# A change to a kernel

A Trainium2 kernel in raw Bass. Each change is traced through the code before it is run; then its result is given, and at the end why.

## The inputs

From the reference program:

~~~python
D_MODEL = 1024
BATCH = 1
SEQ = 128
DEPTH = 1
DEC_BATCH = 1
DEC_SEQ = 512
PAST_LEN = 128
GRID_W = 64
HR = 4
DK_R = 128
DV_R = 128
RET_CHUNK = 64
HG = 4
DK_G = 64
DV_G = 128
GATE_RANK = 16
GLA_TAU = 16.0
GLA_CHUNK = 16
MIX_W = HR * DV_R + HG * DV_G
IN_SIZES = (HR * DK_R, HR * DK_R, HR * DV_R, HR * DV_R,
            HG * DK_G, HG * DK_G, HG * DV_G, HG * DV_G,
            GATE_RANK, GATE_RANK)
IN_COLS = sum(IN_SIZES)
N_GROUPS = 4
EXPERTS_PER_GROUP = 8
N_EXPERTS = N_GROUPS * EXPERTS_PER_GROUP
TOP_K_INNER = 2
D_EXPERT = 256
ROPE_BASE = 10000.0
EPS = 1e-6
kernel_name = 'hybrid_retention_gla_hmoe_diffusion_step'
~~~

The reference program's inputs, by name, type and shape:

~~~text
x_prompt: float32 [1, 128, 1024]
x_sample: float32 [1, 512, 1024]
state_ret_fwd: float32 [1, 1, 4, 128, 128]
state_ret_bwd: float32 [1, 1, 4, 128, 128]
state_gla_fwd: float32 [1, 1, 4, 64, 128]
state_gla_bwd: float32 [1, 1, 4, 64, 128]
c: float32 [1, 1024]
c_ctx: float32 [1024]
w_ada: float32 [1, 1024, 6144]
b_ada: float32 [1, 6144]
norm1_w: float32 [1, 1024]
w_in: float32 [1, 1024, 3616]
ret_decay_fwd: float32 [1, 4]
ret_decay_bwd: float32 [1, 4]
ret_norm_w: float32 [1, 512]
gla_gate_w_fwd: float32 [1, 16, 256]
gla_gate_b_fwd: float32 [1, 256]
gla_gate_w_bwd: float32 [1, 16, 256]
gla_gate_b_bwd: float32 [1, 256]
gla_norm_w: float32 [1, 512]
w_out: float32 [1, 1024, 1024]
norm2_w: float32 [1, 1024]
router_group_w: float32 [1, 1024, 4]
router_group_b: float32 [1, 4]
router_expert_w: float32 [1, 1024, 32]
router_expert_b: float32 [1, 32]
expert_w_gate: float32 [1, 32, 1024, 256]
expert_w_up: float32 [1, 32, 1024, 256]
expert_w_down: float32 [1, 32, 256, 1024]
final_norm_w: float32 [1024]
~~~

## The kernel

This version passes the check below. Parts that the changes do not touch are left out, as marked.

~~~python
from contextlib import ExitStack
import concourse.bass as bass
from concourse import mybir
P = 128
D = 1024
KC = D // P
N_LAT = 512
N_CTX = 128
T = N_LAT + N_CTX
TILES = T // P
CTX = TILES - 1
LT = N_LAT // P
HEADS = 4
GLA_DK = 64
GRID_W = 64
RANK = 16
NE = 32
NG = 4
EPG = NE // NG
DE = 256
FC = DE // P
SLOTS = 64
MAX_OVER = 19
BLOCKS = NE + MAX_OVER
EPS = 1e-6
ITEM = 256
UNIT = KC * ITEM
RING = 4
STRIP = N_LAT + N_LAT - P
LEVELS = [64, 32, 16, 8, 4, 2, 1]
LEV_TILES = [(0, 2), (2, 4), (4, 5)]
IN_COLS = 3616
POOL_TILES = 1
IN_ITEMS = [("gq", 2048, 256), ("gk", 2304, 256), ("glr", 3584, 32),
# ... lines 35 to 37 left out
CARRY_AFTER = 12
LEVEL_AFTER = 4
C_IDENT, C_ROT, C_COS, C_SIN, C_MASK = 0, 128, 256, 768, 1280
C_ONES = C_MASK + 7 * P
C_TRI = C_ONES + P
C_IOTA = C_TRI + P
C_TOK = C_IOTA + 64 + 9
C_POS = C_TOK + TILES
C_ONE = C_POS + 2
C_END = C_ONE + 1
R_RELF, R_RELB, R_TF, R_TB = 0, STRIP, 2 * STRIP, 2 * STRIP + N_LAT
R_END = 2 * STRIP + 2 * N_LAT
# ... lines 50 to 52 left out
ALU = mybir.AluOpType
ACT = mybir.ActivationFunctionType
AX = mybir.AxisListType.X
class Steps:
    def __init__(self, sem, order):
        self.sem, self.order, self.n = sem, list(order), 0
    def done(self, ins, key):
        assert self.order[self.n] == key, (self.order[self.n], key)
        self.n += 1
        ins.then_inc(self.sem, 1)
    def wait(self, eng, key):
        eng.wait_ge(self.sem, self.order.index(key) + 1)
def rots_after(i, c):
    seq = [(i, c) for i in range(3, 7) for c in range(2)] + [(7, 0)]
    return seq[seq.index((i, c)) - 1] if (i, c) in seq[1:] else None
def rest_after(i):
    return [0, 1] if i == 0 else [i + 1]
def sums_after(i):
    return {0: [], 2: [], 3: rest_after(1), 4: rest_after(2) + rest_after(3)}.get(i, rest_after(i - 1))
def plan_loads():
    loads = [("ada", m, i) for m in range(2) for i in range(4)]
    for i in range(len(IN_ITEMS)):
        loads += [("in", i)] + [("rest", r) for r in rest_after(i)]
    return loads + [("out", n) for n in range(D // ITEM)]
# ... lines 77 to 79 left out
    for i, (name, _, w) in enumerate(IN_ITEMS):
# ... lines 81 to 105 left out
def plan_outputs():
    order = [("o", "g", "ctx"), ("rs", "ctx"), ("rkT",), ("o", "g", 0), ("rs", 0, 0), ("rs", 0, 1), ("T", "g", "ctx"),
             ("o", "g", 1), ("rs", 0, 2), ("rs", 0, 3), ("T", "g", 0), ("modT",),
             ("o", "g", 2), ("rst", 0), ("rst", 1), ("T", "g", 1),
             ("o", "g", 3), ("T", "g", 2), ("o", "r", "ctx")] + [("rs", 1, s) for s in range(LT)]
    order += [("T", "g", 3), ("o", "r", 0)]
    for h in range(1, HEADS):
        order += [("rs", h + 1, s) for s in range(LT) if h + 1 < HEADS] + [("T", "r", "ctx" if h == 1 else h - 2), ("o", "r", h)]
    order += [("T", "r", 2), ("T", "r", 3)]
    return [(job, job[1:] if job[0] in "oT" else None) for job in order]
BLOCKS_OUT = [block for job, block in plan_outputs() if job[0] == "o"]
def build(nc, inp, outs):
# ... lines 118 to 121 left out
    JOBS, LOADS = plan_banks(), plan_loads()
# ... lines 123 to 125 left out
    with ExitStack() as ctx:
        def sb(name, shape, dt=F32):
            return ctx.enter_context(nc.sbuf_tensor(name, shape, dt))
        def sem(name):
            return ctx.enter_context(nc.semaphore(name))
        mod_dram = nc.dram_tensor("mod_rows", (2, 6 * D), F32).ap()
        hn_dram = nc.dram_tensor("hn_rows", (T, D), F32).ap()
        ys_dram = nc.dram_tensor("expert_rows", (BLOCKS * SLOTS, D), F32).ap()
        W = sb("weights", [P, 6 * UNIT])
        X = sb("x_rows", [P, TILES, D])
        H = sb("h_cols", [P, KC * T])
        Q = sb("qkv_gates", [P, 3 * KC * T])
        G = sb("attention", [P, 5 * 4 * T])
        ident = sb("ident", [P, P])
        r_used = [0]
        def rs(*shape):
            n = 1
            for v in shape:
                n *= v
            ap = G[:, 5 * D + r_used[0]:5 * D + r_used[0] + n]
            r_used[0] += n
            return ap if len(shape) == 1 else ap.rearrange("p (a b) -> p a b", a=shape[0]) if len(shape) == 2 else \
                ap.rearrange("p (a b c) -> p a b c", a=shape[0], b=shape[1])
# ... lines 149 to 155 left out
        S = sb("small", [P, 1000])
        at = [0]
        def small(*shape):
            n = 1
            for v in shape:
                n *= v
            ap = S[:, at[0]:at[0] + n]
            at[0] += n
            if len(shape) == 2:
                ap = ap.rearrange("p (a b) -> p a b", a=shape[0])
            if len(shape) == 3:
                ap = ap.rearrange("p (a b c) -> p a b c", a=shape[0], b=shape[1])
            return ap
# ... lines 169 to 221 left out
        exb = [Q[:, 0:3 * UNIT], Q[:, 3 * UNIT:6 * UNIT], W[:, 0:3 * UNIT], W[:, 3 * UNIT:6 * UNIT]]
        exd = [v[:, 2 * UNIT:3 * UNIT].rearrange("p (j n) -> p j n", j=FC) for v in exb]
        xg = [H[0:SLOTS, n * D:(n + 1) * D] for n in range(4)]
        xte = [H[:, 4 * D + n * 512:4 * D + (n + 1) * 512].rearrange("p (k s) -> p k s", k=KC) for n in range(2)]
        exgu = [v[:, 0:2 * UNIT].rearrange("p (a k f) -> p a k f", a=2, k=KC) for v in exb]
        yb = [G[:, 3 * D + n * 512:3 * D + (n + 1) * 512] for n in range(2)]
        sil = [G[:, D + n * P:D + (n + 1) * P] for n in range(2)]
        hid = [G[:, D + (2 + n) * P:D + (3 + n) * P] for n in range(2)]
        hidT = [G[:, D + (4 + n) * P:D + (5 + n) * P].rearrange("p (j s) -> p j s", j=FC) for n in range(2)]
        yp = [[Q[:, (2 * t + k) * D:(2 * t + k + 1) * D] for k in range(2)] for t in range(TILES)]
        yo = [W[:, t * D:(t + 1) * D] for t in range(TILES)]
# ... lines 233 to 252 left out
        bank = [ctx.enter_context(nc.psum_tensor(f"bank{n}", [P, 512], F32)) for n in range(8)]
        mod_ps = bank[7]
        filled = [sem(f"bank{n}_filled") for n in range(NB1)]
        drained = [sem(f"bank{n}_drained") for n in range(NB1)]
        def where(job):
            n = job_at[job]
            return n % NB1, n // NB1
        def bk(job):
            return bank[where(job)[0]]
        def is_filled(eng, job):
            b, turn = where(job)
            eng.wait_ge(filled[b], turn + 1)
        def is_drained(eng, job):
            b, turn = where(job)
            eng.wait_ge(drained[b], turn + 1)
        def drains(ins, job):
            ins.then_inc(drained[where(job)[0]], 1)
# ... lines 270 to 283 left out
        NL = len(LEVELS)
# ... lines 285 to 366 left out
        def load_ready(eng, n):
            eng.wait_ge(landed[n % RING], 16 * (n // RING + 1))
# ... lines 369 to 372 left out
        sil_ready, hid_ready, y_filled = sem("silu_ready"), sem("hidden_ready"), sem("expert_done")
        hid_turned, hidT_ready, y_ready = sem("hidden_turned"), sem("hidden_turned_ready"), sem("expert_rows_ready")
        ys_written = [sem(f"expert_rows_written{n}") for n in range(2)]
        ov_gu_landed, ov_dn_landed = sem("overflow_gate_up_landed"), sem("overflow_down_landed")
# ... lines 377 to 391 left out
            def load_gate_up(e, b, s):
                sp.dma_start(exb[b][:, 0:UNIT], ewg_v[bass.ds(e * P, P), :]).then_inc(s, 16)
                sp.dma_start(exb[b][:, UNIT:2 * UNIT], ewu_v[bass.ds(e * P, P), :]).then_inc(s, 16)
            def load_down(e, b, s):
                sp.dma_start(exd[b], ewd_v[bass.ds(e, 1)].rearrange("e (j p) n -> p (e j) n", p=P)).then_inc(s, 16)
# ... lines 397 to 399 left out
            def mod_rows(m, dst):
                for cond in range(2):
                    sp.dma_start(dst[cond], mod_dram[cond:cond + 1, m * D:(m + 1) * D].partition_broadcast(P)).then_inc(s_bc, 16)
# ... lines 403 to 456 left out
        def _(pool):
            chain = [0]
            def link(ins):
                chain[0] += 1
                ins.then_inc(pool_chain, 1)
                pool.wait_ge(pool_chain, chain[0])
# ... lines 463 to 484 left out
            def root(ap, key, rkey):
                dve.wait(pool, key)
                pool_done(nc.gpsimd.tensor_tensor(ap, ap, power[:, 0:ap.shape[1]], ALU.pow), rkey)
# ... lines 488 to 491 left out
            def level_exponents(n):
# ... lines 493 to 496 left out
                shape = [P, 2, nb, h]
                ref = [v[0][:, :, :, 0, h - 1:h].to_broadcast(shape), v[1][:, :, :, 1, 0:1].to_broadcast(shape)]
                if n == 0:
                    dve.wait(pool, "cum")
# ... lines 501 to 507 left out
            for i, (name, _, w) in enumerate(IN_ITEMS):
# ... lines 509 to 514 left out
                if i == 7:
                    for half in range(2):
                        pool.dma_start(ys_dram[NE * SLOTS:, half * 512:(half + 1) * 512].rearrange("(b s) d -> s b d", s=SLOTS),
                                       zero.unsqueeze(1).to_broadcast([SLOTS, MAX_OVER, 512])).then_inc(s_zero, 16)
                if 7 <= i < 7 + HEADS:
                    h = i - 7
# ... lines 521 to 529 left out
                if i == CARRY_AFTER:
                    tb = [tot[:, 2 * d:2 * d + 2, :].unsqueeze(3).to_broadcast([P, 2, TILES, P]) for d in range(2)]
                    tv = [cum[:, d].rearrange("p g (t n) -> p g t n", n=P) for d in range(2)]
                    ov = [lx[:, a].rearrange("p g (t n) -> p g t n", n=P) for a in range(2)]
# ... lines 534 to 543 left out
            def scaled_queries(h):
                act.wait(pool, ("qtab", h))
                if h >= 1:
                    is_filled(pool, ("o", "r", h - 1))
                link(nc.gpsimd.tensor_tensor(qd[0], rqk[:, 0, h, 0:N_LAT], qtab[0], ALU.mult))
                pool_done(nc.gpsimd.tensor_tensor(qd[1], rqk[:, 0, h, 0:N_LAT], qtab[1], ALU.mult), ("qd", h))
# ... lines 550 to 556 left out
            def gather_block(col, b):
                nc.gpsimd.tensor_copy(idxc[b][:, :], idx[:, col]).then_inc(idxc_set, 1)
            def gather_rows(b, count):
                pool.wait_ge(idxc_set, count)
                pool.sem_inc(gathers_begun, 1)
                pool.indirect_dma_start(xg[b], None, hn_dram[:, :], bass.IndirectOffsetOnAxis(ap=idxc[b][:, :].bitcast(U32), axis=0)
                                        ).then_inc(xg_landed[b], 16)
# ... lines 564 to 602 left out
        def _(sc):
            chain = [0]
            def link(ins):
                chain[0] += 1
                ins.then_inc(act_chain, 1)
                sc.wait_ge(act_chain, chain[0])
            f = nc.scalar.activation
            for cond, v in enumerate((c_in[0], c_ctx)):
                sc.dma_start(cT[:, cond, :], v.rearrange("(p k) -> p k", k=KC)).then_inc(s_cond, 16)
            sc.dma_start(ident[:, :], consts[:, C_IDENT:C_IDENT + P]).then_inc(s_ident, 16)
            xs = x_sample.rearrange("a t d -> (a t) d")
            for t in range(TILES):
# ... lines 615 to 638 left out
            def query_tables(h):
                if h == 0:
                    dve.wait(sc, "qkB")
                else:
                    pool_s.wait(sc, ("qd", h - 1))
                link(f(qtab[0], tft[0], ACT.Exp, scale=lg[:, 0, h:h + 1]))
                act.done(f(qtab[1], tft[1], ACT.Exp, scale=lg[:, 1, h:h + 1]), ("qtab", h))
# ... lines 646 to 764 left out
            def turned_tokens(e, n, free):
                sc.wait_ge(xg_turned, e + 1)
                if free is not None:
                    sc.wait_ge(gu_filled, free)
                f(xte[n], bank[n][:, :].rearrange("p (k s) -> p k s", k=KC), ACT.Copy).then_inc(xte_ready, 1)
            def silu(e, n, free):
                sc.wait_ge(gu_filled, e + 1)
                if free is not None:
                    sc.wait_ge(hid_ready, free)
                f(sil[n], bank[2 + n][:, 0:P], ACT.Silu).then_inc(sil_ready, 1)
            def store_rows(e, n, row):
                sc.wait_ge(y_ready, e + 1)
                for half in range(2):
                    sc.dma_start(ys_dram[bass.ds(row, SLOTS), half * 512:(half + 1) * 512],
                                 yb[n][half * SLOTS:(half + 1) * SLOTS, :]).then_inc(ys_written[n], 16)
            def experts(it, first=False, last=False):
                for b in range(4):
                    e = 4 * it + b
                    if not (last and b == 3):
                        silu(e + 1, (b + 1) % 2, None if first and b == 0 else e)
                        turned_tokens(e + 2, b % 2, e + 1)
                    store_rows(e, b % 2, e * SLOTS)
# ... lines 787 to 791 left out
            turned_tokens(1, 1, None)
            experts(0, first=True)
            with sc.Fori(1, NE // 4 - 1) as it:
                experts(it)
            experts(NE // 4 - 1, last=True)
            dve.wait(sc, "dest")
            n_over = sc.value_load(over[0:1, 0:1], min_val=0, max_val=MAX_OVER)
# ... lines 799 to 814 left out
        def _(dv):
            chain = [0]
            def link(ins):
                chain[0] += 1
                ins.then_inc(dve_chain, 1)
                dv.wait_ge(dve_chain, chain[0])
            v = nc.vector
            def mean_square(out, total, n):
                return v.tensor_scalar(out, total, 1.0 / n, EPS, ALU.mult, ALU.add)
# ... lines 824 to 831 left out
            drains(v.tensor_tensor(mcol.rearrange("p (m a) k -> p m a k", m=2),
                                   bk(("mT",))[:, 0:32].rearrange("p (m k a) -> p m a k", m=2, a=2),
                                   bcol.unsqueeze(2).to_broadcast([P, 2, 2, KC]), ALU.add), ("mT",))
            is_drained(dv, ("mT",))
            dve.done(v.scalar_tensor_tensor(mcol[:, 2:4], mcol[:, 2:4], 1.0, n1col.unsqueeze(1).to_broadcast([P, 2, KC]),
                                            ALU.add, ALU.mult), "mcol")
            dve.wait(dv, "mcol")
# ... lines 839 to 851 left out
            def level_scores(n):
                for m, (t0, t1) in enumerate(LEV_TILES):
                    for a in range(2):
# ... lines 855 to 861 left out
                        else:
                            mask = masks[n - 1].bitcast(U32).unsqueeze(1).unsqueeze(1).to_broadcast([P, t1 - t0, 2, P])
                            if (m, a) == (0, 0):
                                is_drained(dv, ("lev", n - 1, 2, 1))
# ... lines 866 to 960 left out
            def pieces(b):
                return bk(("o", *b))[:, :].rearrange("p (a e) -> p a e", a=4)
            def centre(b):
                job, n = ("o", *b), BLOCKS_OUT.index(b)
                is_filled(dv, job)
                if n >= 2:
                    is_filled(dv, ("T", *BLOCKS_OUT[n - 2]))
                link(v.tensor_reduce(st1, pieces(b), AX, ALU.add))
                link(v.tensor_scalar(st1, st1, 1.0 / P, None, ALU.mult))
                dve.done(v.tensor_tensor(onorm[n % 2][:, :, :], pieces(b), st1.unsqueeze(2).to_broadcast([P, 4, P]), ALU.subtract),
                         ("cen", b))
                drains(v.memset(marks[:, n:n + 1], 0.0), job)
            def squares(b):
                act.wait(dv, ("sq", b))
                if BLOCKS_OUT.index(b):
                    dve.wait(dv, ("on", BLOCKS_OUT[BLOCKS_OUT.index(b) - 1]))
                link(v.tensor_reduce(st2, sq, AX, ALU.add))
                dve.done(mean_square(st2, st2, P), ("ms", b))
            def scaled(b):
                pool_s.wait(dv, ("rs", b))
                n = BLOCKS_OUT.index(b)
                o, roots = onorm[n % 2][:, :, :], st2.unsqueeze(2).to_broadcast([P, 4, P])
                if b[0] == "g":
                    if n >= 2:
                        is_filled(dv, ("T", *BLOCKS_OUT[n - 2]))
                    dve.done(v.tensor_tensor(o, pieces(b), roots, ALU.mult), ("on", b))
                    drains(v.memset(marks[:, n:n + 1], 0.0), ("o", *b))
                else:
                    dve.done(v.tensor_tensor(o, o, roots, ALU.mult), ("on", b))
# ... lines 990 to 1003 left out
            for job, b in plan_outputs():
                if job == ("o", "g", 0):
                    dv.wait_ge(mod_summed, 16)
                    dve.done(v.tensor_copy(modc, mod_ps[:, 0:64]), "modc")
                if job == ("modT",):
                    dv.wait_ge(s_mrow, 16 * 4)
# ... lines 1010 to 1031 left out
                elif job == ("rkT",):
                    is_filled(dv, job)
                    act.wait(dv, "wcol")
                    for d in range(2):
                        link(v.tensor_tensor(kdec[:, d], bk(job)[:, :].rearrange("p (h c) -> p h c", h=HEADS),
                                             wcol[:, d].unsqueeze(2).to_broadcast([P, HEADS, P]), ALU.mult))
                    drains(v.memset(st3[:, 1:2], 0.0), job)
                    dve.done(v.memset(st3[:, 2:3], 0.0), "kdec")
# ... lines 1040 to 1071 left out
                dve.done(v.tensor_tensor(o, mt[t % 2].rearrange("p (j k) -> p k j", k=KC),
                                         b2b[cond].rearrange("p (j k) -> p k j", k=KC), ALU.add), ("hn", t))
                if t >= 1:
                    job = ("lg", t - 1)
                    is_filled(dv, job)
                    drains(v.tensor_tensor(lgt[:, t - 1, :], bk(job)[:, 0:36], rbias, ALU.add), job)
            job = ("lg", CTX)
            is_filled(dv, job)
            drains(v.tensor_tensor(lgt[:, CTX, :], bk(job)[:, 0:36], rbias, ALU.add), job)
            is_drained(dv, job)
            def bc(ap, n):
                return ap.unsqueeze(2).to_broadcast([P, ap.shape[1], n])
            def iota(n, rows=TILES):
                return kiota[:, 0:n].unsqueeze(1).to_broadcast([P, rows, n])
            def first_max(x, n):
                m, eq, i = rs(TILES), rs(TILES, n), rs(TILES)
                link(v.tensor_reduce(m, x, AX, ALU.max))
                link(v.tensor_tensor(eq, x, bc(m, n), ALU.is_equal))
                link(v.scalar_tensor_tensor(eq, eq, -100.0, iota(n), ALU.mult, ALU.add))
                link(v.tensor_reduce(i, eq, AX, ALU.min))
                link(v.tensor_scalar(i, i, 100.0, None, ALU.add))
                link(v.tensor_tensor(eq, iota(n), bc(i, n), ALU.is_equal))
                return m, i, eq
            gl = lgt[:, :, 0:NG]
            gm, gi, g_hot = first_max(gl, NG)
            gd = rdiff[:, 0:TILES * NG].rearrange("p (t g) -> p t g", t=TILES)
            link(v.tensor_tensor(gd, gl, bc(gm, NG), ALU.subtract))
            em, es = rs(TILES, NG, EPG), rs(TILES, EPG)
            for t in range(TILES):
                ins = v.tensor_tensor(em[:, t], lgt[:, t, NG:].rearrange("p (g j) -> p g j", g=NG), bc(g_hot[:, t], EPG), ALU.mult)
            link(ins)
            for t in range(TILES):
                ins = v.tensor_reduce(es[:, t], em[:, t].rearrange("p g j -> p j g"), AX, ALU.add)
            link(ins)
            m1, i1, hot1 = first_max(es, EPG)
            es2 = rs(TILES, EPG)
            link(v.scalar_tensor_tensor(es2, hot1, -3.0e38, es, ALU.mult, ALU.add))
            m2, i2, _ = first_max(es2, EPG)
            dve.done(v.tensor_tensor(rdiff[:, TILES * NG:], m2, m1, ALU.subtract), "diffs")
            pk_e, hot = rs(2 * TILES), rs(2 * TILES, NE)
            for k, i in enumerate((i1, i2)):
                link(v.scalar_tensor_tensor(pk_e[:, k * TILES:(k + 1) * TILES], gi, float(EPG), i, ALU.mult, ALU.add))
            link(v.tensor_tensor(hot, iota(NE, 2 * TILES), bc(pk_e, NE), ALU.is_equal))
            dve.done(v.tensor_tensor(oo, hot[:, 0:TILES], hot[:, TILES:], ALU.add), "OO")
            job = ("pos",)
            is_filled(dv, job)
            place = rs(2 * TILES, NE)
            drains(v.tensor_copy(place, bk(job)[:, 0:2 * TILES * NE].rearrange("p (t e) -> p t e", e=NE)), job)
            is_drained(dv, job)
            for t in range(1, TILES):
                link(v.tensor_tensor(place[:, TILES + t], place[:, TILES + t], place[:, TILES + t - 1], ALU.add))
            link(v.tensor_tensor(place[:, 1:TILES], place[:, 1:TILES], place[:, TILES:2 * TILES - 1], ALU.add))
            count = place[:, 2 * TILES - 1]
            tmp = rs(2 * TILES, NE)
            for k in range(2):
                ks = slice(k * TILES, (k + 1) * TILES)
                link(v.tensor_tensor(tmp[:, ks], hot[:, ks], place[:, 0:TILES], ALU.mult))
            pk_p, q, slot = rs(2 * TILES), rs(2 * TILES), rs(2 * TILES)
            link(v.tensor_reduce(pk_p, tmp, AX, ALU.add))
            steps9 = kiota[:, 64:73]
            cmp9, n_ov, ov_end, ov_at = rs(NE, 9), rs(NE), rs(NE), rs(NE)
            link(v.tensor_tensor(cmp9, bc(count, 9), steps9.unsqueeze(1).to_broadcast([P, NE, 9]), ALU.is_gt))
            link(v.tensor_reduce(n_ov, cmp9, AX, ALU.add))
            link(v.tensor_tensor_scan(ov_end, kones[:, 0:NE], n_ov, 0.0, ALU.mult, ALU.add))
            link(v.tensor_tensor(ov_at, ov_end, n_ov, ALU.subtract))
            c2 = rs(2 * TILES, 9)
            link(v.tensor_tensor(c2, bc(pk_p, 9), steps9.unsqueeze(1).to_broadcast([P, 2 * TILES, 9]), ALU.is_ge))
            link(v.tensor_reduce(q, c2, AX, ALU.add))
            link(v.scalar_tensor_tensor(slot, q, -float(SLOTS), pk_p, ALU.mult, ALU.add))
            link(v.tensor_tensor(tmp, hot, ov_at.unsqueeze(1).to_broadcast([P, 2 * TILES, NE]), ALU.mult))
            va, blk, row = rs(2 * TILES), rs(2 * TILES), rs(2 * TILES)
            link(v.tensor_reduce(va, tmp, AX, ALU.add))
            link(v.tensor_tensor(va, va, q, ALU.add))
            link(v.scalar_tensor_tensor(va, va, float(NE - 1), pk_e, ALU.add, ALU.subtract))
            link(v.tensor_scalar(q, q, 1.0, None, ALU.min))
            link(v.tensor_tensor(va, va, q, ALU.mult))
            link(v.tensor_tensor(blk, va, pk_e, ALU.add))
            link(v.scalar_tensor_tensor(row, blk, float(SLOTS), slot, ALU.mult, ALU.add))
            link(v.tensor_tensor(oh_slot, iota(SLOTS, 2 * TILES), bc(slot, SLOTS), ALU.is_equal))
            link(v.tensor_tensor(oh_block, iota(BLOCKS, 2 * TILES), bc(blk, BLOCKS), ALU.is_equal))
            tok = kiota[:, C_TOK - C_IOTA:C_TOK - C_IOTA + TILES]
            for k in range(2):
                ks = slice(k * TILES, (k + 1) * TILES)
                ins = v.tensor_tensor(oh_block[:, ks], oh_block[:, ks], bc(tok, BLOCKS), ALU.mult)
            dve.done(ins, "onehots")
            job = ("idx",)
            is_filled(dv, job)
            drains(v.tensor_copy(idx[:, :], bk(job)[0:SLOTS, 0:BLOCKS]), job)
            is_drained(dv, job)
            dve.done(v.memset(st3[:, 3:4], 0.0), "idx")
            link(v.tensor_copy(dest[:, :], row))
            link(v.tensor_copy(over[0:1, 0:1], ov_end[0:1, NE - 1:NE]))
            cmpo, eob = rs(MAX_OVER, NE), rs(MAX_OVER)
            link(v.tensor_tensor(cmpo[0:1], ov_end[0:1].unsqueeze(1).to_broadcast([1, MAX_OVER, NE]),
                                 kiota[0:1, 0:MAX_OVER].unsqueeze(2).to_broadcast([1, MAX_OVER, NE]), ALU.is_le))
            link(v.tensor_reduce(eob[0:1], cmpo[0:1], AX, ALU.add))
            link(v.tensor_scalar(over[0:1, 1:], eob[0:1], float(NE - 1), None, ALU.min))
            act.wait(dv, "rexp")
            gs, p2 = rs(TILES), rdiff[:, TILES * NG:]
            link(v.tensor_reduce(gs, gd, AX, ALU.add))
            den = rs(TILES)
            link(v.tensor_scalar(den, p2, 1.0, None, ALU.add))
            link(v.tensor_tensor(den, den, gs, ALU.mult))
            link(v.reciprocal(pickw[:, 0, :], den))
            link(v.tensor_tensor(pickw[:, 1, :], pickw[:, 0, :], p2, ALU.mult))
            dve.done(v.memset(st3[:, 0:1], 0.0), "dest")
            def hidden(e, n, free):
                dv.wait_ge(sil_ready, e + 1)
                if free is not None:
                    dv.wait_ge(hid_turned, free)
                v.tensor_tensor(hid[n], sil[n], bank[2 + n][:, P:2 * P], ALU.mult).then_inc(hid_ready, 1)
            def hidden_columns(e, n, free):
                dv.wait_ge(hid_turned, e + 1)
                if free is not None:
                    dv.wait_ge(y_filled, free)
                v.tensor_copy(hidT[n], bank[6 + n][:, 0:P].rearrange("p (j s) -> p j s", j=FC)).then_inc(hidT_ready, 1)
            def expert_rows(e, n, written):
                dv.wait_ge(y_filled, e + 1)
                if written is not None:
                    dv.wait_ge(ys_written[n], written)
                v.tensor_copy(yb[n], bank[4 + n][:, :]).then_inc(y_ready, 1)
            def experts(it, first=False, last=False):
                for b in range(4):
                    e = 4 * it + b
                    if not (last and b == 3):
                        hidden(e + 1, (b + 1) % 2, None if first and b == 0 else e)
                    expert_rows(e, b % 2, None if first and b < 2 else 64 * it + 32 * (b // 2))
                    if not (last and b == 3):
                        hidden_columns(e + 1, (b + 1) % 2, None if first and b == 0 else e)
            for h in range(2):
                dv.wait_ge(s_hnw[h], 16 * (3 - h))
            hidden(0, 0, None)
            hidden_columns(0, 0, None)
            experts(0, first=True)
            with dv.Fori(1, NE // 4 - 1) as it:
                experts(it)
            experts(NE // 4 - 1, last=True)
            n_over = dv.value_load(over[0:1, 0:1], min_val=0, max_val=MAX_OVER)
            with dv.If(n_over > 0):
                with dv.Fori(0, n_over) as i:
                    hidden(NE + i, 0, NE + i)
                    hidden_columns(NE + i, 0, NE + i)
                    expert_rows(NE + i, 0, 32 * (NE // 2) + 32 * i)
            dv.wait_ge(s_fin, 16 * 3)
            def mean_squares(t):
                dv.wait_ge(ss3_ready, t + 1)
                mean_square(rstd[:, t:t + 1], ss[:, t:t + 1], D).then_inc(ms3_ready, 1)
            def final_rows(t):
                dv.wait_ge(rs3_ready, t + 1)
                v.scalar_tensor_tensor(yo[t], X[:, t, :], rstd[:, t:t + 1], fnb, ALU.mult, ALU.mult).then_inc(yo_ready, 1)
            for t in range(TILES):
                y1, y2 = yp[t]
                dv.wait_ge(yp_landed[t][1], 16)
                dv.wait_ge(y1_scaled, t + 1)
                link(v.scalar_tensor_tensor(y2, y2, pickw[:, 1, t:t + 1], y1, ALU.mult, ALU.add))
                link(v.tensor_tensor(y2, y2, g2b[int(t == CTX)], ALU.mult))
                v.tensor_tensor(X[:, t, :], X[:, t, :], y2, ALU.add).then_inc(x3_ready, 1)
                if t >= 1:
                    mean_squares(t - 1)
            mean_squares(CTX)
            for t in range(POOL_TILES, TILES):
                final_rows(t)
        @block.tensor
        def _(te):
            order = [0]
            def starts(job):
                assert JOBS[order[0]] == job, (JOBS[order[0]], job)
                order[0] += 1
                b, turn = where(job)
                if turn:
                    te.wait_ge(drained[b], turn)
                return bank[b]
            def fills(ins, job):
                ins.then_inc(filled[where(job)[0]], 1)
            mm, tr = nc.tensor.matmul, nc.tensor.transpose
            def keep_warm(n):
                for _ in range(n):
                    mm(mod_ps[:, :].rearrange("p (a c) -> p a c", a=4), ident[:, :], ident[:, :].unsqueeze(1).to_broadcast([P, 4, P]),
                       start=True, stop=True)
            act.wait(te, "cS")
            mr = [starts(("mr", n)) for n in range(4)]
            for m in range(2):
                for i in range(4):
                    te.wait_ge(landed[i], 16 * m + 16)
                    w = ring[i].rearrange("p (k c) -> p k c", k=2)
                    for half in range(2):
                        for kk in range(2):
                            ins = mm(mr[2 * m + half][0:2, :], cS[:, :, 2 * i + kk], w[:, kk, half * 512:(half + 1) * 512],
                                     start=(i == kk == 0), stop=(i == 3 and kk == 1))
                        if i == 3:
                            fills(ins, ("mr", 2 * m + half))
                    if i < 3:
                        ins.then_inc(ada_used, 1)
            def turn_modulations():
                for n in range(4):
                    is_drained(te, ("mr", n))
                ps = starts(("mT",))
                for m in range(2):
                    for k in range(KC):
                        o = 2 * (m * KC + k)
                        ins = tr(ps[:, o:o + 2], first_mod_rows[:, m * D + k:(m + 1) * D:KC], ident[0:2, 0:2])
                fills(ins, ("mT",))
            def other_modulations(r):
                dve.wait(te, ("acc", r))
                if r == 0:
                    pool_s.wait(te, "rs0")
                o = mod_ps[:, 0:64].rearrange("p (a n) -> p a n", a=2)
                for a in range(2):
                    for c in range(2):
                        ins = mm(o[:, a, 2 * r + c:2 * r + c + 1], macc[r % 2][:, a, c * P:(c + 1) * P], ones_c, start=True, stop=True)
                ins.then_inc(mod_summed, 1)
            te.wait_ge(s_ident, 32)
            act.wait(te, ("xn", CTX))
            for k in range(KC):
                ps = starts(("xT", k))
                for t in range(LT):
                    ins = tr(ps[:, t * P:(t + 1) * P], xn[:, t, k * P:(k + 1) * P], ident[:, :])
                fills(ins, ("xT", k))
                if k == 1:
                    turn_modulations()
            for half in range(2):
                ps = starts(("xTc", half))
                for k in range(4 * half, 4 * half + 4):
                    ins = tr(ps[:, (k % 4) * P:(k % 4 + 1) * P], xn[:, CTX, k * P:(k + 1) * P], ident[:, :])
                fills(ins, ("xTc", half))
            def rotate(i, c):
                job = ("rot", i, c)
                is_drained(te, ("p", i, c, "lat"))
                if (i, c) == (3, 0):
                    te.wait_ge(s_tail, 32)
                ps = starts(job)
                fills(mm(ps[:, :], rot_m, raw[(2 * (i - 3) + c) % 2], start=True, stop=True), job)
            dve.wait(te, "hT")
            for k in range(1, KC, 2):
                is_drained(te, ("xT", k))
            for i, (name, _, w) in enumerate(IN_ITEMS):
# ... lines 1308 to 1310 left out
                if name in ("gv", "rv"):
                    if rots_after(i, 0) is not None:
                        rotate(*rots_after(i, 0))
                    for t in range(TILES):
                        ps = starts(("v", i, t))
                        for k in range(KC):
                            ins = mm(ps[:, 0:ITEM], hT[:, k, t * P:(t + 1) * P], wt[:, k, :], start=(k == 0), stop=(k == KC - 1))
                        fills(ins, ("v", i, t))
                else:
                    for c in range(max(1, w // P)):
                        m = min(P, w)
                        for part, lo, hi in (("lat", 0, N_LAT), ("ctx", N_LAT, T)):
                            ps = starts(("p", i, c, part))
                            for k in range(KC):
                                ins = mm(ps[0:m, 0:hi - lo], wt[:, k, c * m:(c + 1) * m], hT[:, k, lo:hi],
                                         start=(k == 0), stop=(k == KC - 1))
                            fills(ins, ("p", i, c, part))
# ... lines 1328 to 1331 left out
                if name == "glr":
# ... lines 1333 to 1335 left out
                    for d in range(2):
                        for g in range(2):
                            for part, lo, hi in (("lat", 0, N_LAT), ("ctx", N_LAT, T)):
                                job = ("z", d, g, part)
                                ps = starts(job)
                                fills(mm(ps[:, 0:hi - lo], wgate[:, d, g * P:(g + 1) * P], glrT[:, lo:hi], start=True, stop=True), job)
                n = i - LEVEL_AFTER
                if 0 <= n <= NL:
                    dve.wait(te, ("lqk", n))
                    for m, (t0, t1) in enumerate(LEV_TILES):
                        for a in range(2):
# ... lines 1347 to 1349 left out
                            for t in range(t0, t1):
                                for g in range(2):
                                    tt, o = slice(t * P, (t + 1) * P), (2 * (t - t0) + g) * P
                                    keys = (lqk if n < NL else gqk)[pp, 1, g, tt]
                                    ins = mm(ps[:, o:o + P], keys, lqk[pp, 0, g, tt], start=True, stop=True)
                            fills(ins, job)
                if i == CARRY_AFTER + 1:
                    for d in range(2):
                        dve.wait(te, ("qkF", "qkB")[d])
                        for g in range(2):
                            job = ("kT", d, g)
                            ps = starts(job)
                            for n in range(4):
                                t = CTX if n == 0 else (n - 1, LT - n)[d]
                                ins = tr(ps[:, n * P:(n + 1) * P], (lqk, lx)[d][:, 1, g, t * P:(t + 1) * P], ident[:, :])
                            fills(ins, job)
                    for n in range(4):
                        for d in range(2):
# ... lines 1368 to 1373 left out
                            for h in range(HEADS):
                                g, a = h // 2, h % 2
                                ins = mm(ps[GLA_DK * a:GLA_DK * (a + 1), g * P:(g + 1) * P],
                                         kTok[:, 4 * d + n, g, GLA_DK * a:GLA_DK * (a + 1)],
                                         vv[:, t, 512 + h * P:512 + (h + 1) * P], start=True, stop=True)
                            fills(ins, job)
            for job, b in plan_outputs():
# ... lines 1381 to 1387 left out
                        is_drained(te, ("gu", d, 3))
                if job[0] == "T":
                    dve.wait(te, ("on", b))
                if job in (("rst", 0), ("rst", 1)):
                    dve.wait(te, "kdec")
                if job == ("o", "r", "ctx"):
                    dve.wait(te, "cmask")
                    te.wait_ge(s_rs0, 32)
                if job[0:2] == ("o", "r") and b[1] != "ctx":
                    dve.wait(te, ("rm", b[1]))
                    pool_s.wait(te, ("qd", b[1]))
                ps = starts(job)
                if job[0] == "T":
                    for a in range(4):
                        ins = tr(ps[:, a * P:(a + 1) * P], onorm[BLOCKS_OUT.index(b) % 2][:, a, :], ident[:, :])
                elif job == ("modT",):
                    ins = tr(ps[0:64, 0:P], modc, ident[:, :])
                elif job == ("o", "g", "ctx"):
                    for h in range(HEADS):
                        ins = mm(ps[:, h * P:(h + 1) * P], att[:, CTX, h, :], vv[:, CTX, 512 + h * P:512 + (h + 1) * P],
                                 start=True, stop=True)
                elif job[0:2] == ("o", "g"):
                    h = b[1]
                    g, pp = h // 2, slice(GLA_DK * (h % 2), GLA_DK * (h % 2 + 1))
                    for t in range(LT):
                        o, tt = ps[:, t * P:(t + 1) * P], slice(t * P, (t + 1) * P)
                        mm(o, att[:, t, h, :], vv[:, t, 512 + h * P:512 + (h + 1) * P], start=True, stop=False)
                        mm(o, lqk[pp, 0, g, tt], gst[pp, 0, t, g, :], start=False, stop=False)
                        ins = mm(o, lx[pp, 0, g, tt], gst[pp, 1, LT - 1 - t, g, :], start=False, stop=True)
                elif job == ("rs", "ctx"):
                    for h in range(HEADS):
                        ins = mm(ps[:, h * P:(h + 1) * P], rqk[:, 1, h, N_LAT:T], rqk[:, 0, h, N_LAT:T], start=True, stop=True)
                elif job == ("rkT",):
                    for h in range(HEADS):
                        ins = tr(ps[:, h * P:(h + 1) * P], rqk[:, 1, h, N_LAT:T], ident[:, :])
                elif job[0] == "rst":
                    for h in range(HEADS):
                        ins = mm(ps[:, h * P:(h + 1) * P], kdec[:, job[1], h, :], vv[:, CTX, h * P:(h + 1) * P], start=True, stop=True)
                elif job[0] == "rs":
                    _, h, s = job
                    ins = mm(ps[:, :], rqk[:, 1, h, s * P:(s + 1) * P], rqk[:, 0, h, 0:N_LAT], start=True, stop=True)
                elif job == ("o", "r", "ctx"):
                    for h in range(HEADS):
                        ins = mm(ps[:, h * P:(h + 1) * P], cmask[:, h, :], vv[:, CTX, h * P:(h + 1) * P], start=True, stop=True)
                else:
                    h = b[1]
                    for t in range(LT):
                        o, tt = ps[:, t * P:(t + 1) * P], slice(t * P, (t + 1) * P)
                        for s in range(LT):
                            mm(o, rmask[h][:, s, tt], vv[:, s, h * P:(h + 1) * P], start=(s == 0), stop=False)
                        for d in range(2):
                            ins = mm(o, qd[d][:, tt], rstate[:, d, h, :], start=False, stop=(d == 1))
                fills(ins, job)
            def router(t):
                dve.wait(te, ("hn", t))
                for half in range(2):
                    ps = starts(("hT", t, half))
                    for k in range(4 * half, 4 * half + 4):
                        ins = tr(ps[:, (k % 4) * P:(k % 4 + 1) * P], hn[t % 2][:, k * P:(k + 1) * P], ident[:, :])
                    fills(ins, ("hT", t, half))
                te.wait_ge(s_rt, 16 * 5)
                ps = starts(("lg", t))
                for half in range(2):
                    is_drained(te, ("hT", t, half))
                for k in range(KC):
                    ins = mm(ps[:, 0:36], hnT[:, k, :], rtw[:, k, :], start=(k == 0), stop=(k == KC - 1))
                fills(ins, ("lg", t))
            is_drained(te, ("T", "r", HEADS - 1))
            for t in range(TILES):
                for n in range(4):
                    ld = LOADS.index(("out", n))
                    load_ready(te, ld)
                    wt = ring[ld % RING].rearrange("p (k c) -> p k c", k=KC)
                    ps = starts(("mix", t, n))
                    for k in range(KC):
                        ins = mm(ps[:, 0:ITEM], hT[:, k, t * P:(t + 1) * P], wt[:, k, :], start=(k == 0), stop=(k == KC - 1))
                    fills(ins, ("mix", t, n))
                if t >= 1:
                    router(t - 1)
            keep_warm(3)
            router(CTX)
            keep_warm(8)
            dve.wait(te, "OO")
            ps = starts(("pos",))
            both = oo.rearrange("p t e -> p (t e)")
            mm(ps[:, 0:TILES * NE], ktri, both, start=True, stop=True)
            ins = mm(ps[:, TILES * NE:2 * TILES * NE], kones, both, start=True, stop=True)
            fills(ins, ("pos",))
            keep_warm(11)
            dve.wait(te, "onehots")
            ps = starts(("idx",))
            for n in range(2 * TILES):
                ins = mm(ps[0:SLOTS, 0:BLOCKS], oh_slot[:, n, :], oh_block[:, n, :], start=(n == 0), stop=(n == 2 * TILES - 1))
            fills(ins, ("idx",))
            assert order[0] == len(JOBS)
            for j in JOBS[-NB1:]:
                is_drained(te, j)
            keep_warm(4)
            def turn_tokens(e, n, b, gathered, free):
                te.wait_ge(xg_landed[b], gathered)
                if free is not None:
                    te.wait_ge(xte_ready, free)
                te.sem_inc(turns_begun, 1)
                for k in range(KC):
                    ins = tr(bank[n][:, k * SLOTS:(k + 1) * SLOTS], xg[b][:, k * P:(k + 1) * P], ident[0:SLOTS, 0:SLOTS])
                ins.then_inc(xg_turned, 1)
            def gate_up(e, n, b, free):
                te.wait_ge(xte_ready, e + 1)
                if free is not None:
                    te.wait_ge(hid_ready, free)
                for k in range(KC):
                    for j in range(FC):
                        ins = mm(bank[2 + n][j * SLOTS:(j + 1) * SLOTS, 0:2 * P], xte[n][:, k, :],
                                 exgu[b][:, :, k, j * P:(j + 1) * P], start=(k == 0), stop=(k == KC - 1))
                ins.then_inc(gu_filled, 1)
            def turn_hidden(e, n, free):
                te.wait_ge(hid_ready, e + 1)
                if free is not None:
                    te.wait_ge(hidT_ready, free)
                tr(bank[6 + n][:, 0:P], hid[n], ident[:, :]).then_inc(hid_turned, 1)
            def down(e, n, b, free):
                te.wait_ge(hidT_ready, e + 1)
                if free is not None:
                    te.wait_ge(y_ready, free)
                for j in range(FC):
                    for half in range(2):
                        ins = mm(bank[4 + n][half * SLOTS:(half + 1) * SLOTS, :], hidT[n][:, j, :],
                                 exd[b][:, j, half * 512:(half + 1) * 512], start=(j == 0), stop=(j == FC - 1))
                ins.then_inc(y_filled, 1)
            def experts(it, first=False, last=False):
                for b in range(4):
                    e = 4 * it + b
                    if not (last and b == 3):
                        te.wait_ge(gu_landed[(b + 1) % 4], 32 * it + (32 if b < 3 else 64))
                        gate_up(e + 1, (b + 1) % 2, (b + 1) % 4, None if first and b == 0 else e)
                        turn_tokens(e + 2, b % 2, (b + 2) % 4, 16 * it + (16 if b < 2 else 32), e + 1)
                    te.wait_ge(dn_landed[b], 16 * it + 16)
                    down(e, b % 2, b, None if first and b < 2 else e - 1)
                    if not (last and b == 3):
                        turn_hidden(e + 1, (b + 1) % 2, None if first and b == 0 else e)
            turn_tokens(0, 0, 0, 16, None)
            te.wait_ge(gu_landed[0], 32)
            gate_up(0, 0, 0, None)
            turn_tokens(1, 1, 1, 16, None)
            turn_hidden(0, 0, None)
            experts(0, first=True)
            with te.Fori(1, NE // 4 - 1) as it:
                experts(it)
            experts(NE // 4 - 1, last=True)
            dve.wait(te, "dest")
            n_over = te.value_load(over[0:1, 0:1], min_val=0, max_val=MAX_OVER)
            with te.If(n_over > 0):
                with te.Fori(0, n_over) as i:
                    turn_tokens(NE + 1 + i, 0, 0, 16 * (NE // 4 + 2) + 16 * i, NE + 1 + i)
                    te.wait_ge(ov_gu_landed, 32 * i + 32)
                    te.wait_ge(xte_ready, NE + 2 + i)
                    for k in range(KC):
                        for j in range(FC):
                            ins = mm(bank[2][j * SLOTS:(j + 1) * SLOTS, 0:2 * P], xte[0][:, k, :],
                                     exgu[0][:, :, k, j * P:(j + 1) * P], start=(k == 0), stop=(k == KC - 1))
                    ins.then_inc(gu_filled, 1)
                    turn_hidden(NE + i, 0, NE + i)
                    te.wait_ge(ov_dn_landed, 16 * i + 16)
                    down(NE + i, 0, 0, NE + i)
def host_constants():
    import numpy as np
    f = np.float32
    c = np.zeros((P, C_END), f)
    c[:, C_IDENT:C_IDENT + P] = np.eye(P)
    half, quarter = P // 2, P // 4
    rot = np.zeros((P, P), f)
    for base in (0, half):
        for i in range(quarter):
            rot[base + quarter + i, base + i] = -1.0
            rot[base + i, base + quarter + i] = 1.0
    c[:, C_ROT:C_ROT + P] = rot
    freqs = f(10000.0) ** (-np.arange(quarter, dtype=f) / f(quarter))
    t = np.arange(N_LAT)
    pos = np.stack([(t // GRID_W).astype(f), (t % GRID_W).astype(f)])
    for p in range(P):
        ang = (pos[p // half] * freqs[p % quarter]).astype(f)
        c[p, C_COS:C_COS + N_LAT] = np.cos(ang)
        c[p, C_SIN:C_SIN + N_LAT] = np.sin(ang)
    i, j = np.arange(P)[:, None], np.arange(P)[None, :]
    for n, h in enumerate(LEVELS[1:]):
        c[:, C_MASK + n * P:C_MASK + (n + 1) * P] = (i // (2 * h) == j // (2 * h)) & (i // h != j // h)
    c[:, C_MASK + 6 * P:C_MASK + 7 * P] = np.eye(P)
    c[:, C_ONES:C_ONES + P] = 1.0
    c[:, C_TRI:C_TRI + P] = i < j
    c[:, C_IOTA:C_IOTA + 64] = np.arange(64)
    c[:, C_IOTA + 64:C_IOTA + 73] = SLOTS * np.arange(1, 10)
    c[:, C_TOK:C_TOK + TILES] = np.arange(P)[:, None] + P * np.arange(TILES)
    c[:, C_POS] = np.arange(P)
    c[:, C_POS + 1] = P - 1 - np.arange(P)
    c[:, C_ONE] = (np.arange(P) % 32) // 8 == 2
    rc = np.zeros((P, R_END), f)
    rel = (np.arange(STRIP)[None, :] - np.arange(P)[:, None] - (N_LAT - P)).astype(f)
    rc[:, R_RELF:R_RELF + STRIP] = np.maximum(rel, 0)
    rc[:, R_RELB:R_RELB + STRIP] = np.maximum(-rel, 0)
    rc[:, R_TF:R_TF + N_LAT] = t + 1
    rc[:, R_TB:R_TB + N_LAT] = N_LAT - t
    return c, rc
_INS = ["x_prompt", "x_sample", "state_ret_fwd", "state_ret_bwd", "state_gla_fwd", "state_gla_bwd", "c", "c_ctx",
        "w_ada", "b_ada", "norm1_w", "w_in", "ret_decay_fwd", "ret_decay_bwd", "ret_norm_w", "gla_gate_w_fwd",
        "gla_gate_b_fwd", "gla_gate_w_bwd", "gla_gate_b_bwd", "gla_norm_w", "w_out", "norm2_w", "router_group_w",
        "router_group_b", "router_expert_w", "router_expert_b", "expert_w_gate", "expert_w_up", "expert_w_down",
        "final_norm_w"]
_OUTS = [(1, N_CTX, D), (1, N_LAT, D), (1, 1, HEADS, P, P), (1, 1, HEADS, P, P), (1, 1, HEADS, GLA_DK, P),
         (1, 1, HEADS, GLA_DK, P)]
def kernel(**inputs):
    import numpy as np
    import concourse.bacc as bacc
    from concourse.bass_utils import run_bass_kernel_spmd
    nc = bacc.Bacc("TRN2", target_bir_lowering=False, num_devices=1)
    arrays, ins = {}, []
    given = [(name, np.ascontiguousarray(inputs[name])) for name in _INS]
    for name, a in given + list(zip(("consts", "rconsts"), host_constants())):
        arrays[f"in_{name}"] = a
        ins.append(nc.dram_tensor(f"in_{name}", a.shape, mybir.dt.from_np(a.dtype), kind="ExternalInput").ap())
    outs = [nc.dram_tensor(f"out_{i}", shape, F32, kind="ExternalOutput").ap() for i, shape in enumerate(_OUTS)]
    build(nc, ins, outs)
    r = run_bass_kernel_spmd(nc, [arrays], core_ids=[0])
    return tuple(r.results[0][f"out_{i}"] for i in range(len(_OUTS)))
~~~

## The check

Each version is built for the chip and then run in the instruction-level simulator with its race detector on. The run must end, and the outputs must be finite and agree with the reference within bounds. A version can fail by a data race, a semaphore race, a deadlock, NaN or inf, wrong values, a read of memory that it has not written, or a refusal by the build. The simulator fills memory that was never written with NaN and refuses most reads of bytes that still belong to an earlier tile.

## Change 1, to the kernel above

~~~diff
--- before.py
+++ after.py
@@ -1500,6 +1500,10 @@
                         ins = mm(bank[2 + n][j * SLOTS:(j + 1) * SLOTS, 0:2 * P], xte[n][:, k, :],
                                  exgu[b][:, :, k, j * P:(j + 1) * P], start=(k == 0), stop=(k == KC - 1))
                 ins.then_inc(gu_filled, 1)
+            def fill_idle(n):
+                for _ in range(n):
+                    mm(mod_ps[:, P:4 * P].rearrange("p (a c) -> p a c", a=3), ident[:, :],
+                       ident[:, :].unsqueeze(1).to_broadcast([P, 3, P]), start=True, stop=True)
             def turn_hidden(e, n, free):
                 te.wait_ge(hid_ready, e + 1)
                 if free is not None:
@@ -1525,6 +1529,7 @@
                     down(e, b % 2, b, None if first and b < 2 else e - 1)
                     if not (last and b == 3):
                         turn_hidden(e + 1, (b + 1) % 2, None if first and b == 0 else e)
+                        fill_idle(4)
             turn_tokens(0, 0, 0, 16, None)
             te.wait_ge(gu_landed[0], 32)
             gate_up(0, 0, 0, None)
~~~

### Trace

1. Inventory.
- Hunk 1 adds `fill_idle(n)`: n matmuls on TensorE into `mod_ps[:, P:4 * P]`, seen as 3 blocks of 128 columns. Both operands are `ident`. Each has start and stop true, with no wait and no increment. `mod_ps = bank[7]`, so this is bank 7, columns 128 to 511, all partitions.
- Hunk 2 calls `fill_idle(4)` in TensorE's `experts`, directly after `turn_hidden(e + 1, (b + 1) % 2, ...)` and under the same `if not (last and b == 3)`. The overflow loop gets no call.

2. Are the operands legal? The output is fp32, 384 columns, 1536 bytes, starting at byte 512 of a 2048-byte bank, so it stays inside one bank. The stationary operand is 128x128. The moving operand is `ident[:, :].unsqueeze(1).to_broadcast([P, 3, P])`, 384 columns. `ident` is loaded long before, and `te.wait_ge(s_ident, 32)` precedes its first transposes. `keep_warm` issues the same form with 4 blocks. Shapes agree, and no unwritten byte is read.

3. Does anything lose its data? The only expert-phase use of bank 7 is `tr(bank[6 + n][:, 0:P], hid[n], ident[:, :])` with n = 1: columns 0 to 127. The fills write columns 128 to 511, so the bytes are disjoint. Their start flag clears written-bits over the whole bank, but the Trainium skill's PSUM page says that bits, not data, are cleared. The transpose accumulates onto nothing, so its values stay intact.

4. Who reads bank 7, and when? VectorE does in `hidden_columns`: `v.tensor_copy(hidT[n], bank[6 + n][:, 0:P]...)`, after `dv.wait_ge(hid_turned, e + 1)`. Its completion raises `hidT_ready`.

5. First trip, it = 0, b = 0, e = 0. TensorE runs `gate_up(1, 1, 1, None)`, `turn_tokens(2, 0, 2, 16, 1)`, then `down(0, 0, 0, None)`, which waits for `hidT_ready` >= 1. Next comes `turn_hidden(1, 1, None)`: it waits for `hid_ready` >= 2, transposes into `bank[7][:, 0:128]`, and raises `hid_turned` to 2. Four fills into bank 7 follow with no wait between.
VectorE meanwhile runs `hidden(1, 1, None)`, then `expert_rows(0, 0, None)` once `y_filled` reaches 1, then `hidden_columns(1, 1, None)`. That last call waits for `hid_turned` >= 2 and reads `bank[7][:, 0:128]`. The same increment that admits this read comes from the instruction directly ahead of the fills on TensorE. Question: does anything hold the fills until the copy ends?

6. The wait naming that copy would be `hidT_ready` >= 2. TensorE first asks for it in `down(1, 1, 1, None)`, through `te.wait_ge(hidT_ready, e + 1)` with e = 1. That stands in trip b = 1, after all four fills and after `gate_up(2, ...)`. In the other direction, VectorE's wait is met by the transpose and says nothing about the fills, which increment nothing. So PE write and DVE read of bank 7 are unordered both ways.

7. b = 1, e = 1: `down(1, ...)` waits for `hidT_ready` >= 2, so the copy out of bank 7 is finished. `turn_hidden(2, 0, 1)` then writes bank 6, whose reader uses bank 6. The fills into bank 7 have no live reader, so this trip is clean. b = 3 closes alike: `down(e, ...)` with odd e waits for that copy.

8. b = 2, e = 2: `turn_hidden(3, 1, 2)` waits for `hidT_ready` >= 2, transposes into bank 7, and fills follow while `hidden_columns(3, 1, 2)` may read. Middle trip it = 4, b = 0, e = 16: `turn_hidden(17, 1, 16)` gives the same pair. Last trip it = 7: b = 0 and b = 2 repeat it with e + 1 = 29 and 31; b = 3 makes no call. The uncovered pair recurs twice per trip.

9. Do disjoint columns excuse it? The PSUM page states that TensorE writing and VectorE reading one bank and 32-partition quadrant at once raises a collision even at disjoint columns, with wrong data for the reader. Both accesses span all 128 partitions, so all four quadrants are shared.

10. Does the earlier `keep_warm` pattern cover this? `keep_warm(4)` runs before any expert transpose. The modulations' `modc` copy from `mod_ps` ends well before, being followed by the `modT` chain and `is_drained(te, ("T", "r", HEADS - 1))`. Those fills have no concurrent reader, unlike the new ones.

11. Could a hang come sooner? No count changes, since the fills neither wait nor increment. The left-out bank plan concerns jobs already drained before this phase, so it does not bear on this pair.

12. Forecast: the only fault is bank 7 written by the fills while VectorE copies the turned hidden rows of odd experts, first at expert 1. The missing order exists on every schedule, and the overlap is likely because one increment releases the reader while the fills are next in TensorE's queue. A PSUM bank conflict should be reported first.

Verdict before the run: it fails with a data race (chance of passing: 7 in 100).

### Result

The version failed with a data race.

~~~text
PsumBankConflict: PSUM bank conflict (core 0): DVE READ(bank7) and the earlier PE WRITE(bank7) both use PSUM bank 7, partitions 0-31, and nothing orders them: the earlier instruction is PE instruction #1441 and engine DVE is only synchronized with PE instructions through #1437.
Prior Instruction I-4583 :  PE Matmult out=[dt.float32@bank7_set+128:[[512, 128], [1, 384]]] in=[dt.float32@ident_set:[[128, 128], [0, 3], [1, 128]], dt.float32@ident_set:[[128, 128], [1, 128]]] start_tensor_calc=True stop_tensor_calc=True tile_size=(128, 128) tile_position=(0, 0) 
Current Instruction I-2541 : DVE TensorCopy wait:S[hidden_turned]>=2 out=[dt.float32@attention_set+1664:[[12800, 128], [1, 128]]] in=[dt.float32@bank7_set:[[512, 128], [1, 128]]]  update:S[hidden_turned_ready]++1
  Fil
~~~

## Trying a fix

Steps 5 and 6 found it: PE #1437 is expert 1's transpose, #1441 the fourth fill at `bank7_set+128`, and the DVE copy waits only for `hidden_turned` >= 2. The fills need the other bank, whose copy `down(e, ...)` has just awaited. The message is cut after `Fil`.

~~~diff
--- before.py
+++ after.py
@@ -1501,7 +1501,7 @@
                                  exgu[b][:, :, k, j * P:(j + 1) * P], start=(k == 0), stop=(k == KC - 1))
                 ins.then_inc(gu_filled, 1)
-            def fill_idle(n):
+            def fill_idle(n, b):
                 for _ in range(n):
-                    mm(mod_ps[:, P:4 * P].rearrange("p (a c) -> p a c", a=3), ident[:, :],
+                    mm(bank[6 + b][:, P:4 * P].rearrange("p (a c) -> p a c", a=3), ident[:, :],
                        ident[:, :].unsqueeze(1).to_broadcast([P, 3, P]), start=True, stop=True)
             def turn_hidden(e, n, free):
@@ -1530,5 +1530,5 @@
                     if not (last and b == 3):
                         turn_hidden(e + 1, (b + 1) % 2, None if first and b == 0 else e)
-                        fill_idle(4)
+                        fill_idle(4, b % 2)
             turn_tokens(0, 0, 0, 16, None)
             te.wait_ge(gu_landed[0], 32)
~~~

After `down(e, ...)` has waited for `hidT_ready` >= e + 1, the copy out of `bank[6 + b % 2]` is over. The fills precede that bank's next transpose on TensorE, and its `hid_turned` increment admits the next copy. No count or space changes. Bank 6 is newly filled; its earlier jobs are drained before the experts. A left-out use of it is the small remaining risk. Chance of passing: 94 in 100.

The patched version passed the check.

The pass confirms that no reported conflict remains once the fills take `bank[6 + b % 2]`; the patched version was not run on a chip. It cures the fault: each group of four fills follows a completed copy from its bank. The forecast says that bank 6's earlier jobs are drained, which rests on the left-out bank plan. No wait was added and no overlap is given up. "The fills need the other bank" is too strong: calling `fill_idle` between `down` and `turn_hidden` would also order them.

## Why change 1 failed

The deciding rule comes from the message and the Trainium skill's PSUM page: two engines may not use one bank and quadrant unordered, whatever the columns. Before the change, the next write to bank 7 after expert 1's transpose was `turn_hidden(3, ...)`, behind the wait in `down(1, ...)`.

On a chip, overlap would raise `PSUM_COLLISION` and mostly give the reader wrong data. Overlap is likely, not run.

The trace in hindsight. Steps 5, 6 and 9 decided it and hold. Step 7 already held the key to the repair: after `down(e, ...)` the bank of expert e has no live reader, so the patched version fills that bank. Step 10's ordering of the `modc` copy through the `modT` chain rests partly on left-out lines, and no reported pair contradicts it.

To carry over. When filler matmuls are added into a PSUM bank, list every other engine's read or write of that bank in the same 32-partition quadrants, and find the wait that puts each wholly before or wholly after the fills. Disjoint columns, or a semaphore raised by the TensorE instruction ahead of the fills, do not order them against a later reader.
